# A change to a kernel

A Trainium2 kernel in Tile for eight cores. Each change is traced through the code before it is run; then its result is given, and at the end why.

## The inputs

From the reference program:

~~~python
D_MODEL = 1024
BATCH = 1
SEQ = 1024
DEPTH = 1
ATT_HEADS = 8
ATT_HEAD_DIM = 64
ATT_WIDTH = ATT_HEADS * ATT_HEAD_DIM
ATT_PATTERNS = ((128, 1), (512, 4), (2048, 16))
ATT_BLOCK = 128
SSD_HEADS = 8
SSD_HEAD_DIM = 64
SSD_WIDTH = SSD_HEADS * SSD_HEAD_DIM
SSD_GROUPS = 2
SSD_STATE = 128
SSD_CHUNK = 128
SSD_CONV_CH = SSD_WIDTH + 2 * SSD_GROUPS * SSD_STATE
DT_MIN = 0.001
DT_MAX = 0.1
LRU_WIDTH = 512
LRU_BLOCKS = 8
LRU_BLOCK_W = LRU_WIDTH // LRU_BLOCKS
LRU_C = 8.0
CONV_WIDTH = 4
D_MIX = ATT_WIDTH + SSD_WIDTH + LRU_WIDTH
IN_COLS = 3 * ATT_WIDTH + SSD_WIDTH + SSD_CONV_CH + SSD_HEADS + 2 * LRU_WIDTH
D_FF = ((8 * D_MODEL + 3 * 256 - 1) // (3 * 256)) * 256
NORM_EPS = 1e-6
SSD_NORM_EPS = 1e-5
kernel_name = 'hybrid_dilated_attn_ssd_rglru_block'
~~~

The reference program's inputs, by name, type and shape, before any split over the cores:

~~~text
x: bfloat16 [1, 1024, 1024]
norm_mix: bfloat16 [1, 1024]
w_in: bfloat16 [1, 1024, 4104]
ssd_conv_w: bfloat16 [1, 4, 1024]
ssd_conv_b: bfloat16 [1, 1024]
ssd_dt_bias: bfloat16 [1, 8]
ssd_a_log: bfloat16 [1, 8]
ssd_d: bfloat16 [1, 8]
ssd_norm: bfloat16 [1, 512]
lru_conv_w: bfloat16 [1, 4, 512]
lru_conv_b: bfloat16 [1, 512]
lru_wa: bfloat16 [1, 8, 64, 64]
lru_ba: bfloat16 [1, 512]
lru_wx: bfloat16 [1, 8, 64, 64]
lru_bx: bfloat16 [1, 512]
lru_lambda: bfloat16 [1, 512]
w_out: bfloat16 [1, 1536, 1024]
norm_ffn: bfloat16 [1, 1024]
w_gate: bfloat16 [1, 1024, 2816]
w_up: bfloat16 [1, 1024, 2816]
w_down: bfloat16 [1, 2816, 1024]
norm_final: bfloat16 [1024]
~~~

## The kernel

This version passes the check below. Parts that the changes do not touch are left out, as marked.

~~~python
import math
import ml_dtypes
import numpy as np
import concourse.bass as bass
import concourse.tile as tile
from concourse import mybir
BF = mybir.dt.bfloat16
F32 = mybir.dt.float32
ACT = mybir.ActivationFunctionType
OP = mybir.AluOpType
AX = mybir.AxisListType
ET = mybir.EngineType
GROUPS = [list(range(8))]
EIGHT = ("core_a", "core_b", "hbm")
NEG = -1.0e30
ACT_FLIPS = (6, 4, 2, 0)
def input_shard_spec():
    return {
        "lru_conv_w": (None, None, EIGHT),
        "lru_conv_b": (None, EIGHT),
        "lru_ba": (None, EIGHT),
        "lru_bx": (None, EIGHT),
# ... lines 23 to 29 left out
def _attention_bias():
    q = np.arange(128)[:, None]
    out = np.full((8, 128, 1024), NEG, np.float32)
    for d in range(8):
# ... lines 34 to 39 left out
        for h in range(8):
            slope = 2.0 ** -(h + 1)
            val = np.where(count > 0, np.log(np.maximum(count, 1)) - slope * dist, NEG)
            out[h, :, (7 - d) * 128 : (8 - d) * 128] = val
    return out
def _consts_bf16():
    out = np.zeros((128, 256), ml_dtypes.bfloat16)
    out[:, :128] = np.eye(128)
    j = np.arange(128)[:, None]
    i = np.arange(128)[None, :]
    out[:, 128:] = np.where(i >= j, 0.0, NEG)
    return out
class Plan:
    HOP = 0.2
    def __init__(self):
        self.tasks = {}
        self.credits = {}
    def task(self, name, engine, dur, deps, fn, alloc="", frees="", at=0.0):
        assert name not in self.tasks, name
        self.tasks[name] = (engine, dur, list(deps), fn, (alloc or "").split(), frees.split(), at)
    def run(self):
        tasks = self.tasks
        users = {n: [] for n in tasks}
        for n, t in tasks.items():
            for d in t[2]:
                users[d].append(n)
        rank = {}
        def longest(n):
            if n not in rank:
                rank[n] = tasks[n][1] + max([longest(u) + self.HOP for u in users[n]], default=0.0)
            return rank[n]
        for n in tasks:
            longest(n)
        done, free_at, todo = {}, {}, list(tasks)
        slots = {k: [0.0] * v for k, v in self.credits.items()}
        order = []
        while todo:
            best = None
            for n in todo:
                engine, dur, deps, _, alloc, _, at = tasks[n]
                if any(d not in done for d in deps):
                    continue
                start = max([free_at.get(engine, 0.0), at] + [done[d] + self.HOP for d in deps])
                if any(not slots[a] for a in alloc):
                    continue
                start = max([start] + [min(slots[a]) for a in alloc])
                key = (round(start / 0.15), -rank[n])
                if best is None or key < best[0]:
                    best = (key, start, n)
            assert best is not None, todo
            _, start, n = best
            engine, dur, _, fn, alloc, frees, _ = tasks[n]
            for a in alloc:
                slots[a].remove(min(slots[a]))
            done[n] = free_at[engine] = start + dur
            for kind in frees:
                slots[kind].append(done[n] + self.HOP)
            todo.remove(n)
            order.append((start, n))
            fn()
        self.order = order
def kernel(tc, ins, outs):
    nc = tc.nc
    PE, DVE, SC, POOL, SP = nc.tensor, nc.vector, nc.scalar, nc.gpsimd, nc.sync
    out = outs[0]
    c_bf = nc.inline_tensor(_consts_bf16(), name="c_bf")
    c_tri = nc.inline_tensor(np.triu(np.ones((128, 128))).astype(ml_dtypes.bfloat16), name="c_tri")
# ... lines 107 to 112 left out
    def after(one, befores):
        for before in befores:
            tc.add_manual_dep(one.ins, before.ins.name, nosync, reason="issue order")
    def act(dst, src, func, **kw):
        one = SC.activation(dst, src, func, **kw)
        after(one, act_groups[-1][:1] + (act_groups[-2] if len(act_groups) > 1 else []))
        act_groups[-1].append(one)
        return one
    def next_table(name):
        one = SC.preload_act_table_set(name)
        after(one, act_groups[-1])
        act_groups.append([one])
    w_in = ins["w_in"][0]
    main = tc.sbuf_pool(name="main", bufs=1)
    psA = tc.psum_pool(name="psA", bufs=2)
    psB = tc.psum_pool(name="psB", bufs=4)
    with main as mp, psA as pa, psB as pb:
        def bank():
            return pb.tile([128, 512], F32, name="bank", tag="bank", bufs=3)
        def bank_bf():
            return pb.tile([128, 1024], BF, name="bankb", tag="bank", bufs=3)
        def spare():
            return pb.tile([128, 512], F32, name="po", tag="po", bufs=1)
        def spare_bf():
            return pb.tile([128, 1024], BF, name="pob", tag="po", bufs=1)
        def two_banks():
            return pa.tile([128, 1024], F32, name="big", tag="big")
        x_sb = mp.tile([128, 1024], BF, name="x_sb")
        cb = mp.tile([128, 256], BF, name="cb")
        ident = cb[:, 0:128]
        maskneg = cb[:, 128:256]
        gfin = mp.tile([128, 1024], BF, name="gfin")
        nssd = mp.tile([128, 512], BF, name="nssd")
        gcol = mp.tile([128, 16], F32, name="gcol")
        mhalf = mp.tile([128, 2], F32, name="mhalf")
        tiny = mp.tile([128, 4], F32, name="tiny")
        wo = [mp.tile([128, 4, 1024], BF, name=f"wo{i}") for i in range(3)]
        fch = [(512 * i, min(512, 2816 - 512 * i)) for i in range(6)]
        wg, wu = {}, {}
        for i in range(3):
            wg[i] = mp.tile([128, 8, fch[i][1]], BF, name=f"wg{i}")
            wu[i] = mp.tile([128, 8, fch[i][1]], BF, name=f"wu{i}")
        att_r = mp.tile([128, 8, 64], BF, name="att_r")
        lru_r = mp.tile([128, 8, 64], BF, name="lru_r")
        ssd_r = mp.tile([128, 8, 64], BF, name="ssd_r")
        y_sb = mp.tile([128, 1024], BF, name="y_sb")
        p1 = tc.sbuf_pool(name="phase1", bufs=1)
        sp1 = p1.__enter__()
        xT = sp1.tile([128, 8, 1024], BF, name="xT")
        bcall = sp1.tile([128, 4, 1024], BF, name="bcall")
# ... lines 163 to 168 left out
        with cc_guard as cc:
            s_bc, s_att, s_lru, s_ssd = cc.sems
            grow = sp1.tile([16, 128], BF, name="grow")
            x_v = ins["x"][0].rearrange("(t p) f -> p t f", p=128)
            xin = []
            def load_x(n, pieces):
                xi = sp1.tile([128, 2, 1024], BF, name=f"xin{n}", tag="xin", bufs=4)
                w = 2 // pieces
                for i in range(pieces):
                    SP.dma_start(out=xi[:, i * w : i * w + w], in_=x_v[:, 2 * n + i * w : 2 * n + i * w + w, :])
                xin.append(xi)
# ... lines 180 to 187 left out
            wi = sp1.tile([128, 8, 520], BF, name="wi")
# ... lines 189 to 192 left out
            XS, GX = 257, 385
            def load_w(eng, idx, dst0, src, g, c):
                for j in range(g):
                    eng.dma_start(
                        out=wi[:, :, dst0 + j * c : dst0 + j * c + c],
                        in_=src[:, :, j, bass.ds(idx, 1), :].rearrange("p k o c -> p k (o c)"),
                    )
# ... lines 200 to 205 left out
            prow = sp1.tile([8, 128], BF, name="prow")
            prow2 = sp1.tile([16, 128], BF, name="prow2")
# ... lines 208 to 236 left out
            wax = sp1.tile([128, 2, 64], BF, name="wax")
# ... lines 238 to 240 left out
            tri = sp1.tile([128, 128], BF, name="tri")
            SP.dma_start(out=tri[:], in_=c_tri[:, :])
            bias = sp1.tile([128, 1024], F32, name="bias")
# ... lines 244 to 251 left out
            def stream_load(dst, src):
                for j in range(dst.shape[1] // 2):
                    one = SP.dma_start(out=dst[:, 2 * j : 2 * j + 2], in_=src[:, 2 * j : 2 * j + 2])
                    if len(stream) >= 3:
                        tc.add_manual_dep(one.ins, stream[-3].ins.name, dep, reason="dma window")
                    stream.append(one)
# ... lines 258 to 263 left out
            def load_ffn(i):
                f0, fn = fch[i]
                stream_load(wg[i][:], wg_v[:, :, f0 : f0 + fn])
                stream_load(wu[i][:], wu_v[:, :, f0 : f0 + fn])
            for i in range(3):
                load_ffn(i)
            def rms_scale(ss, n, inv, eps, dst):
                DVE.tensor_scalar(ss, ss, inv, eps, OP.mult, OP.add)
                POOL.tensor_tensor(dst, ss, mhalf[:, 0:n], OP.pow)
            plan = Plan()
            T = plan.task
            POOL.memset(mhalf[:], -0.5)
            DVE.memset(tiny[:, 0:1], 1.0e-18)
            DVE.memset(tiny[:, 1:2], math.log(0.5))
            DVE.memset(tiny[:, 2:3], 1.0e-6)
            DVE.memset(tiny[:, 3:4], 1.0e-5)
            xp1 = sp1.tile([128, 1028], BF, name="xp1")
            DVE.memset(xp1[:, 0:3], 0.0)
            xp2 = sp1.tile([128, 1028], BF, name="xp2")
            DVE.memset(xp2[:, 0:3], 0.0)
            qk = sp1.tile([128, 1024], BF, name="qk")
            qz = sp1.tile([128, 1024], BF, name="qz")
            POOL.memset(qz[0:64, :], 0.0)
            d0 = sp1.tile([128, 64, 8], F32, name="d0")
            DVE.memset(d0[:, :, 0], 0.0)
            sq = sp1.tile([128, 1024], BF, name="sq")
            ssx = sp1.tile([128, 8], F32, name="ssx")
            rstd = sp1.tile([128, 8], F32, name="rstd")
            rpair = sp1.tile([128, 2, 8], BF, name="rpair")
            R = sp1.tile([128, 1024], F32, name="R")
            cw1 = sp1.tile([128, 8], F32, name="cw1")
            cw = sp1.tile([128, 16], F32, name="cw")
            diag1 = sp1.tile([128, 4, 128], BF, name="diag1")
            diag2 = sp1.tile([128, 4, 64], BF, name="diag2")
            dI = sp1.tile([128, 128], BF, name="dI")
            hba = sp1.tile([128, 2], F32, name="hba")
            pt = sp1.tile([128, 8], F32, name="pt")
            c4 = sp1.tile([128, 2], F32, name="c4")
            aneg = sp1.tile([128, 1], F32, name="aneg")
            xsbc = sp1.tile([128, 1024], BF, name="xsbc")
            vz = sp1.tile([128, 8, 128], BF, name="vz")
            szn = sp1.tile([128, 8, 64], BF, name="szn")
            dtr = sp1.tile([128, 8], F32, name="dtr")
            gg = sp1.tile([128, 512], BF, name="gg")
            xc = sp1.tile([128, 512], BF, name="xc")
            tri2 = sp1.tile([128, 2, 512], F32, name="tri2", tag="xin", bufs=4)
            tr, ti = tri2[:, 0, :], tri2[:, 1, :]
            ll = sp1.tile([128, 2, 512], F32, name="ll", tag="xin", bufs=4)
            l1, l2 = ll[:, 0, :], ll[:, 1, :]
            th = sp1.tile([128, 512], F32, name="th")
            lru_s = sp1.tile([128, 8, 64], BF, name="lru_s")
            ssd_s = sp1.tile([128, 8, 64], BF, name="ssd_s")
            att_s = sp1.tile([128, 8, 64], BF, name="att_s")
            ps = {}
            def half(hf, off=0):
                return slice(off + 512 * hf, off + 512 * hf + 512)
            def gcol_in():
                ps["g"] = spare_bf()
                PE.transpose(ps["g"][:, 0:16], grow[:], ident[0:16, 0:16])
            T("tabA", "ACT", 1.3, [], lambda: next_table("natural_log_exp_and_others"))
            T("gT", "PE", 0.1, [], gcol_in, alloc="po", at=5.0)
            T("gcol", "DVE", 0.1, ["gT"], lambda: DVE.tensor_copy(gcol[:], ps["g"][:, 0:16]), frees="po")
            def x_parts(t):
                xi = xin[t // 2][:, t % 2, :]
                def tp():
                    ps["x%d" % t] = pa.tile([128, 2048], BF, name="bigb", tag="big")
                    for k in range(8):
                        PE.transpose(ps["x%d" % t][:, 128 * k : 128 * k + 128], xi[:, 128 * k : 128 * k + 128], ident)
                def ev():
                    DVE.tensor_tensor(
                        xT[:, :, 128 * t : 128 * t + 128],
                        ps["x%d" % t][:, 0:1024].rearrange("p (k r) -> p k r", k=8),
                        gcol[:, 0:8].unsqueeze(2).to_broadcast([128, 8, 128]),
                        OP.mult,
                    )
                at = (3.9, 4.7, 6.3, 6.3, 7.9, 7.9, 9.5, 9.5)[t]
                T(f"xT{t}", "PE", 0.7, ["gT"], tp, alloc="big", at=at)
                T(f"xE{t}", "DVE", 1.14, [f"xT{t}", "gcol"], ev, frees="big")
                T(
                    f"sq{t}", "ACT", 1.0, ["tabA"], lambda: act(sq[:], xi, ACT.Square, accum_out=ssx[:, t : t + 1]), at=at
                )
            for t in range(8):
                x_parts(t)
            def row_scales(hf):
                h4 = slice(4 * hf, 4 * hf + 4)
                act(rstd[:, h4], ssx[:, h4], ACT.Ln, scale=1.0 / 1024, bias=tiny[:, 2:3])
                act(rstd[:, h4], rstd[:, h4], ACT.Exp, scale=-0.5)
                act(rpair[:, 0, h4], rstd[:, h4], ACT.Copy)
            def row_low(hf):
                h4 = slice(4 * hf, 4 * hf + 4)
                POOL.tensor_tensor(rpair[:, 1, h4], rstd[:, h4], rpair[:, 0, h4], OP.subtract)
            def row_spread(hf):
                rps = ps["r%d" % hf] = spare()
                for u in range(4):
                    for v in range(2):
                        PE.matmul(
                            rps[:, 128 * u : 128 * u + 128],
                            rpair[:, v, 4 * hf + u : 4 * hf + u + 1].to_broadcast([128, 128]), ident,
                            start=v == 0, stop=v == 1,
                        )
            for hf in range(2):
# ... lines 365 to 370 left out
                )
            def columns(key, src):
                ps[key] = spare_bf()
                PE.transpose(ps[key][:, 0:16], src[:], ident[0:16, 0:16])
            def columns_small(key, src):
                ps[key] = spare_bf()
                PE.transpose(ps[key][:, 0:8], src[:], ident[0:8, 0:8])
            T("p1T", "PE", 0.1, ["gT"], lambda: columns_small("p1", prow), alloc="po", at=12.0)
            T("p1", "ACT", 0.1, ["p1T"], lambda: act(cw1[:, 0:8], ps["p1"][:, 0:8], ACT.Copy), frees="po")
            def diags1():
                for t in range(4):
                    act(diag1[:, t, :], ident, ACT.Copy, scale=cw1[:, t : t + 1])
# ... lines 383 to 385 left out
            def pool_params():
                for t in range(4):
                    POOL.tensor_scalar(
                        diag2[64:128, t, :], ident[64:128, 64:128], cw[64:128, 9 + t : 10 + t], None, OP.mult
                    )
                POOL.tensor_scalar(hba[:], cw[:, 6:8], 0.5, None, OP.mult)
            T("diag2", "POOL", 1.9, ["p2"], pool_params)
            def lam_dve():
                DVE.scalar_tensor_tensor(pt[:, 0:1], cw1[:, 5:6], -1.0, cw1[:, 5:6], OP.mult, OP.max)
                DVE.tensor_scalar(pt[:, 4:5], cw1[:, 5:6], -1.0, 0.0, OP.mult, OP.max)
            def lam_act():
                act(pt[:, 1:2], pt[:, 0:1], ACT.Exp, scale=-1.0)
                act(pt[:, 2:3], pt[:, 1:2], ACT.Ln, bias=1.0)
                act(pt[:, 3:4], cw1[:, 6:7], ACT.Exp)
            def lam_end():
                DVE.tensor_tensor(pt[:, 4:5], pt[:, 4:5], pt[:, 2:3], OP.add)
                DVE.tensor_scalar(c4[:, 0:1], pt[:, 4:5], 4.0, None, OP.mult)
                DVE.tensor_scalar(c4[:, 1:2], pt[:, 4:5], -4.0, None, OP.mult)
                DVE.tensor_scalar(aneg[:], pt[:, 3:4], -1.0, None, OP.mult)
            T("lam1", "DVE", 0.15, ["p1"], lam_dve)
            T("lam2", "ACT", 0.3, ["lam1", "tabA"], lam_act)
            T("lam3", "DVE", 0.3, ["lam2"], lam_end)
            T("dI", "POOL", 0.6, ["p2"], lambda: POOL.tensor_scalar(dI[:], ident, cw[:, 15:16], None, OP.mult))
            def project(key, c0, hf):
                pp = ps[key] = bank()
                for k in range(8):
                    PE.matmul(pp[:], wi[:, k, c0 : c0 + 128], xT[:, k, half(hf)], start=k == 0, stop=k == 7)
            def natural(a):
                pp = ps["D%d" % a] = bank()
                for b in range(2):
                    t = 2 * a + b
                    for k in range(8):
                        PE.matmul(
                            pp[:, 256 * b : 256 * b + 129], xT[:, k, 128 * t : 128 * t + 128], wi[:, k, 128:257],
                            start=k == 0, stop=k == 7,
                        )
            def natural_out(a):
                for b in range(2):
                    t = 2 * a + b
                    act(vz[:, t, :], ps["D%d" % a][:, 256 * b : 256 * b + 128], ACT.Copy, scale=rstd[:, t : t + 1])
            def dt_out(a):
                ts = slice(2 * a, 2 * a + 2)
                DVE.tensor_tensor(
                    dtr[:, ts], ps["D%d" % a][:].rearrange("p (b c) -> p b c", b=2)[:, :, 128], rstd[:, ts], OP.mult
                )
            def conv1(hf):
                pp = ps["cv%d" % hf] = bank()
                for t in range(4):
                    PE.matmul(pp[:], diag1[:, t, :], xp1[:, t + 512 * hf : t + 512 * hf + 512], start=t == 0, stop=t == 3)
            tiles = [[f"xE{t}" for t in range(4)], [f"xE{t}" for t in range(8)]]
            ctab = ["rs0", "rs1", "lam2"]
            T("tabB", "ACT", 1.3, ctab, lambda: next_table("silu_and_others"))
            for hf in range(2):
                T(f"A{hf}", "PE", 2.2, tiles[hf], lambda hf=hf: project("A%d" % hf, XS, hf), alloc="bank", at=15.0)
                T(
                    f"Ae{hf}", "DVE", 0.6, [f"A{hf}", f"R{hf}"],
                    lambda hf=hf: DVE.tensor_tensor(xp1[:, half(hf, 3)], ps["A%d" % hf][:], R[:, half(hf)], OP.mult),
                    frees="bank",
                )
            for hf in range(2):
                T(
                    f"cv{hf}", "PE", 1.1, ["diag1", f"Ae{hf}"] + (["Ae0"] if hf else []), lambda hf=hf: conv1(hf),
                    alloc="bank",
                )
                T(
                    f"cs{hf}", "ACT", 0.6, [f"cv{hf}", "tabB"],
                    lambda hf=hf: act(xsbc[:, half(hf)], ps["cv%d" % hf][:], ACT.Silu, bias=cw1[:, 4:5]), frees="bank",
                )
            def send_bc():
                cc.remote_dma_broadcast_einops(
                    bcall[:], xsbc[64:128, :], remote_sem=s_bc, repeat="R (k p) s -> S (R p) k s", sizes={"k": 4}
                )
                cc.wait_inc(s_bc, 16, acquire=[bcall[:]])
            T("bc", "POOL", 0.3, ["cs0", "cs1"], send_bc)
            for a in range(4):
                T(f"D{a}", "PE", 1.1, [f"xE{2 * a}", f"xE{2 * a + 1}"], lambda a=a: natural(a), alloc="bank", at=12.4)
                T(f"Dt{a}", "DVE", 0.1, [f"D{a}", f"rs{a // 2}"], lambda a=a: dt_out(a))
                T(f"De{a}", "ACT", 0.5, [f"D{a}", f"Dt{a}"], lambda a=a: natural_out(a), frees="bank")
            De = [f"De{a}" for a in range(4)]
            T("szn", "ACT", 0.55, De + ["tabB"], lambda: act(szn[:], vz[:, :, 64:128], ACT.Silu))
            T("dtr", "DVE", 0.07, [f"Dt{a}" for a in range(4)] + ["p2"], lambda: DVE.tensor_scalar(dtr[:], dtr[:], cw[:, 13:14], None, OP.add))
            T("tabC", "ACT", 1.3, ["cs0", "cs1", "szn"], lambda: next_table("gelu_apprx_tanh_and_others"))
            for hf in range(2):
                T(f"B{hf}", "PE", 2.1, tiles[hf], lambda hf=hf: project("B%d" % hf, GX, hf), alloc="bank", at=16.5)
                T(
                    f"Be{hf}", "DVE", 0.6, [f"B{hf}", f"R{hf}"],
                    lambda hf=hf: DVE.tensor_tensor(xp2[:, half(hf, 3)], ps["B%d" % hf][:], R[:, half(hf)], OP.mult),
                    frees="bank",
                )
                T(
                    f"gg{hf}", "ACT", 0.53, [f"Be{hf}", "tabC"],
                    lambda hf=hf: act(gg[64 * hf : 64 * hf + 64, :], xp2[0:64, half(hf, 3)], ACT.Gelu_apprx_tanh),
                )
            def qk_out(hf):
                DVE.tensor_tensor(qk[:, half(hf)], ps["C%d" % hf][:], R[:, half(hf)], OP.mult)
                DVE.tensor_scalar(qz[64:128, half(hf)], qk[0:64, half(hf)], 0.125, None, OP.mult)
            for hf in range(2):
                T(f"C{hf}", "PE", 2.1, tiles[hf], lambda hf=hf: project("C%d" % hf, 0, hf), alloc="bank", at=18.0)
                T(f"Ce{hf}", "DVE", 0.8, [f"C{hf}", f"R{hf}"], lambda hf=hf: qk_out(hf), frees="bank")
            def lru_conv():
                pcv = ps["lc"] = bank()
                for hf in range(2):
                    for t in range(4):
                        PE.matmul(
                            pcv[64 * hf : 64 * hf + 64, :], diag2[64:128, t, :],
                            xp2[64:128, t + 512 * hf : t + 512 * hf + 512], start=t == 0, stop=t == 3,
                        )
            def gates(n):
                pp = ps["gt%d" % n] = bank()
                for hf in range(2):
                    h64 = slice(64 * hf, 64 * hf + 64)
                    PE.matmul(pp[h64, :], wax[h64, n, :], xc[h64, :], start=True, stop=True)
            T("lc", "PE", 2.4, ["Be0", "Be1", "diag2"], lru_conv, alloc="bank")
            T("xc", "DVE", 0.66, ["lc", "p2"], lambda: DVE.tensor_scalar(xc[:], ps["lc"][:], cw[:, 5:6], None, OP.add), frees="bank")
            for n, dst in ((0, tr), (1, ti)):
                T(f"gt{n}", "PE", 0.5, ["xc"], lambda n=n: gates(n), alloc="bank")
                T(
                    f"tn{n}", "ACT", 0.6, [f"gt{n}", "tabC", "diag2"],
                    lambda n=n, dst=dst: act(dst[:], ps["gt%d" % n][:], ACT.Tanh, scale=0.5, bias=hba[:, n : n + 1]),
                    frees="bank",
                )
            T(
                "th", "ACT", 0.71, ["tn0", "lam3"],
                lambda: act(th[:], tr[:], ACT.Tanh, scale=c4[:, 0:1], bias=c4[:, 0:1]),
            )
            T("tabD", "ACT", 1.3, ["th", "tn1", "gg0", "gg1"], lambda: next_table("natural_log_exp_and_others"))
            a_t = sp1.tile([128, 512], F32, name="a_t")
            hs = sp1.tile([128, 512], F32, name="hs")
            hg = sp1.tile([128, 512], BF, name="hg")
            carry = sp1.tile([128, 1], F32, name="carry")
            T("ti1", "DVE", 0.6, ["tn1"], lambda: DVE.scalar_tensor_tensor(ti[:], ti[:], 1.0, xc[:], OP.add, OP.mult))
            T("l1", "ACT", 0.6, ["tabD"], lambda: act(l1[:], th[:], ACT.Ln, scale=2.0, bias=tiny[:, 0:1]))
            T("l2", "ACT", 0.53, ["tabD"], lambda: act(l2[:], th[:], ACT.Ln, bias=1.0))
            T("ls", "DVE", 0.6, ["l1", "l2"], lambda: DVE.tensor_tensor(l1[:], l1[:], l2[:], OP.subtract))
            T("at", "ACT", 0.71, ["tabD"], lambda: act(a_t[:], tr[:], ACT.Exp, scale=c4[:, 1:2], bias=c4[:, 1:2]))
            T("le", "ACT", 0.61, ["ls"], lambda: act(l2[:], l1[:], ACT.Exp, scale=0.5, bias=tiny[:, 1:2]))
            T("ti2", "DVE", 0.6, ["le", "ti1"], lambda: DVE.tensor_tensor(ti[:], ti[:], l2[:], OP.mult))
            T(
                "sc0", "DVE", 1.15, ["ti2", "at"],
                lambda: DVE.tensor_tensor_scan(hs[0:64, :], a_t[0:64, :], ti[0:64, :], 0.0, OP.mult, OP.add),
            )
            def scan1():
                DVE.tensor_copy(carry[64:128, :], hs[0:64, 511:512])
                DVE.tensor_tensor_scan(
                    hs[64:128, :], a_t[64:128, :], ti[64:128, :], carry[64:128, :], OP.mult, OP.add
                )
            T("sc1", "DVE", 1.35, ["sc0"], scan1)
            T("hg", "DVE", 0.6, ["sc1", "gg1"], lambda: DVE.tensor_tensor(hg[:], hs[:], gg[:], OP.mult))
            def hg_t():
                ps["hg"] = bank_bf()
                for b in range(4):
                    PE.transpose(ps["hg"][:, 128 * b : 128 * b + 128], hg[:, 128 * b : 128 * b + 128], ident)
            T("hT", "PE", 0.3, ["hg"], hg_t, alloc="bank")
            T(
                "lo", "DVE", 0.33, ["hT"],
                lambda: DVE.tensor_copy(
                    lru_s[:].rearrange("p (h b) c -> p b h c", h=2),
                    ps["hg"][:, 0:512].rearrange("p (b h c) -> p b h c", b=4, h=2),
                ),
                frees="bank",
            )
            T(
                "lx", "POOL", 0.3, ["lo"],
                lambda: cc.remote_dma_broadcast_einops(lru_r[:], lru_s[:], remote_sem=s_lru, rearrange="R p S f -> S p R f"),
            )
            sd = sp1.tile([128, 10, 8], F32, name="sd")
            dtv, dA, nacs, eacs, rl, dec, cdv, w2d, tmp, tmp2 = [sd[:, i, :] for i in range(10)]
            dpair = sp1.tile([128, 2, 8], BF, name="dpair")
            BT = sp1.tile([128, 1024], BF, name="BT")
            CT = sp1.tile([128, 1024], BF, name="CT")
            xnat = sp1.tile([128, 8, 64], BF, name="xnat")
            bnat = sp1.tile([128, 1024], BF, name="bnat")
            Lt = sp1.tile([128, 8, 128], BF, name="Lt")
            xdd = sp1.tile([128, 8, 64], BF, name="xdd")
            Mt = sp1.tile([128, 8, 128], BF, name="Mt")
            prev = sp1.tile([128, 64, 8], BF, name="prev")
            yt = sp1.tile([128, 8, 64], F32, name="yt")
            lnb = sp1.tile([128, 2, 8], F32, name="lnb")
            gsel = pidg // 4
            def pick_b():
                POOL.tensor_copy(BT[:], bcall[:, bass.ds(gsel, 1), :].rearrange("p o s -> p (o s)"))
            def pick_c():
                POOL.tensor_copy(CT[:], bcall[:, bass.ds(gsel + 2, 1), :].rearrange("p o s -> p (o s)"))
            T("air", "AIR", 6.0, ["bc"], lambda: None)
            T("BT", "POOL", 1.5, ["air"], pick_b)
            T("CT", "POOL", 1.5, ["air"], pick_c)
            def row_transposes(key, src):
                ps[key] = bank_bf()
                for c in range(8):
                    PE.transpose(ps[key][:, 128 * c : 128 * c + 128], src[:, 128 * c : 128 * c + 128], ident)
            T("xsT", "PE", 0.5, ["cs0", "cs1"], lambda: row_transposes("xs", xsbc), alloc="bank")
            T(
                "xnat", "ACT", 0.48, ["xsT"],
# ... lines 579 to 583 left out
            def soft():
                act(tmp, tmp, ACT.Exp, scale=-1.0)
                act(tmp, tmp, ACT.Ln, bias=1.0)
            def dt_ops():
                DVE.scalar_tensor_tensor(dtv, dtr[:], 0.0, tmp, OP.max, OP.add)
                DVE.tensor_scalar(dA, dtv, aneg[:], None, OP.mult)
                DVE.tensor_copy(dpair[:, 0, :], dA)
                DVE.tensor_tensor(dpair[:, 1, :], dA, dpair[:, 0, :], OP.subtract)
                DVE.tensor_scalar(lnb[:, 0, :], dtv, 1.0e-37, None, OP.max)
# ... lines 593 to 595 left out
            def acs():
                ps["ac"] = bank()
                for v in range(2):
                    PE.matmul(ps["ac"][:, 0:8], tri[:], dpair[:, v, :], start=v == 0, stop=v == 1)
            def acs_out():
                DVE.tensor_scalar(nacs, ps["ac"][:, 0:8], -1.0, None, OP.mult)
                DVE.tensor_tensor(lnb[:, 0, :], lnb[:, 1, :], nacs, OP.add)
# ... lines 603 to 605 left out
            def decay(hf):
                pr = ps["pr%d" % hf] = bank()
                for q in range(4):
                    c = 4 * hf + q
                    o = pr[:, 128 * q : 128 * q + 128]
                    for v in range(2):
                        PE.matmul(o, dpair[:, v, c : c + 1].to_broadcast([128, 128]), tri[:], start=v == 0, stop=False)
                    PE.matmul(o, ident, maskneg, start=False, stop=True)
            def decay_out(hf):
                for q in range(4):
                    c = 4 * hf + q
                    act(Lt[:, c, :], ps["pr%d" % hf][:, 128 * q : 128 * q + 128], ACT.Exp, bias=lnb[:, 0, c : c + 1])
            def last_rows(hf):
                DVE.tensor_copy(
                    sd[:, 4, 4 * hf : 4 * hf + 4], ps["pr%d" % hf][:].rearrange("p (c i) -> p c i", c=4)[:, :, 127]
                )
# ... lines 622 to 626 left out
            def decs():
                act(dec, tmp2, ACT.Exp)
                act(cdv, rl, ACT.Exp)
            T("d2", "ACT", 0.2, ["d1"], decs)
            def xdd_ops():
                DVE.tensor_tensor(w2d, dtv, dec, OP.mult)
                DVE.tensor_tensor(xdd[:], xnat[:], w2d.unsqueeze(2).to_broadcast([128, 8, 64]), OP.mult)
# ... lines 634 to 638 left out
            def states():
                ps["st"] = bank()
                pstv = ps["st"][:].rearrange("p (f c) -> p f c", c=8)
                DVE.memset(pstv[:, :, 0], 0.0)
                for c in range(7):
                    PE.matmul(pstv[:, :, c + 1], bnat[:, 128 * c : 128 * c + 128], xdd[:, c, :], start=True, stop=True)
            T("st", "PE", 0.5, ["xdd", "bnat"], states, alloc="bank")
            T(
                "pv", "DVE", 1.15, ["st", "d0"],
                lambda: DVE.tensor_tensor_scan(
                    prev[:].rearrange("p f c -> p (f c)"), d0[:].rearrange("p f c -> p (f c)"), ps["st"][:],
                    0.0, OP.mult, OP.add,
                ),
                frees="bank",
            )
            def gram(hf):
                pg = ps["G%d" % hf] = bank()
                for q in range(4):
                    cs = slice(128 * (4 * hf + q), 128 * (4 * hf + q) + 128)
                    PE.matmul(pg[:, 128 * q : 128 * q + 128], BT[:, cs], CT[:, cs], start=True, stop=True)
            def gram_out(hf):
                DVE.tensor_tensor(
                    Mt[:, 4 * hf : 4 * hf + 4, :].rearrange("p c i -> p (c i)"), ps["G%d" % hf][:],
                    Lt[:, 4 * hf : 4 * hf + 4, :].rearrange("p c i -> p (c i)"), OP.mult,
                )
# ... lines 664 to 666 left out
            def y_off():
                ps["yo"] = bank()
                for c in range(8):
                    PE.matmul(
                        ps["yo"][:, 64 * c : 64 * c + 64], CT[:, 128 * c : 128 * c + 128], prev[:, :, c],
                        start=True, stop=True,
                    )
            def y_diag():
                ps["yd"] = bank()
                for c in range(8):
                    o = ps["yd"][:, 64 * c : 64 * c + 64]
                    PE.matmul(o, Mt[:, c, :], xnat[:, c, :], start=True, stop=False)
                    PE.matmul(o, dI[:], xnat[:, c, :], start=False, stop=True)
            def y_scale():
                DVE.tensor_tensor(
                    yt[:], ps["yo"][:].rearrange("p (c f) -> p c f", c=8), eacs.unsqueeze(2).to_broadcast([128, 8, 64]),
                    OP.mult,
                )
            T("yd", "PE", 0.6, ["Mt0", "Mt1", "xnat", "dI"], y_diag, alloc="bank")
            T("yo", "PE", 0.4, ["pv", "CT"], y_off, alloc="bank")
            T("ys", "DVE", 0.6, ["yo", "ea"], y_scale, frees="bank")
            T(
                "ya", "DVE", 0.6, ["ys", "yd"],
                lambda: DVE.tensor_tensor(yt[:], ps["yd"][:].rearrange("p (c f) -> p c f", c=8), yt[:], OP.add),
                frees="bank",
            )
            T("yz", "DVE", 0.6, ["ya", "szn"], lambda: DVE.tensor_tensor(ssd_s[:], yt[:], szn[:], OP.mult))
            T(
                "sx", "POOL", 0.3, ["yz"],
                lambda: cc.remote_dma_broadcast_einops(ssd_r[:], ssd_s[:], remote_sem=s_ssd, rearrange="R p S f -> S p R f"),
            )
            att_pool = tc.sbuf_pool(name="attn", bufs=2)
            ap_ = att_pool.__enter__()
            negm = sp1.tile([128, 8], F32, name="negm")
            den = sp1.tile([128, 8], F32, name="den")
            rden = sp1.tile([128, 8], F32, name="rden")
            at_t = {}
            def att(n):
                nk = 128 * (n + 1)
                w = (n + 1) / 8.0
                def score():
                    ps["S%d" % n] = two_banks()
                    for c0 in range(0, nk, 512):
                        c1 = min(nk, c0 + 512)
                        PE.matmul(
                            ps["S%d" % n][:, c0:c1], qz[:, 128 * n : 128 * n + 128], qk[:, c0:c1], start=True, stop=True
                        )
                def bias_max():
                    at_t["sb", n] = ap_.tile([128, 1024], F32, name="sb")
                    DVE.tensor_tensor_reduce(
                        at_t["sb", n][:, 0:nk], ps["S%d" % n][:, 0:nk], bias[:, 1024 - nk : 1024], -1.0, 3.0e38,
                        OP.add, OP.min, negm[:, n : n + 1],
                    )
                def expo():
                    at_t["pe", n] = ap_.tile([128, 1024], BF, name="pexp")
                    act(
                        at_t["pe", n][:, 0:nk], at_t["sb", n][:, 0:nk], ACT.Exp, scale=-1.0, bias=negm[:, n : n + 1],
                        accum_out=den[:, n : n + 1],
                    )
                def flip():
                    ps["T%d" % n] = bank_bf()
                    for m in range(n + 1):
                        PE.transpose(
                            ps["T%d" % n][:, 128 * m : 128 * m + 128], at_t["pe", n][:, 128 * m : 128 * m + 128], ident
                        )
                def flip_out():
                    at_t["pT", n] = ap_.tile([128, 1024], BF, name="pT")
                    if n in ACT_FLIPS:
                        act(at_t["pT", n][:, 0:nk], ps["T%d" % n][:, 0:nk], ACT.Copy)
                    else:
                        DVE.tensor_copy(at_t["pT", n][:, 0:nk], ps["T%d" % n][:, 0:nk])
                def value():
                    ps["O%d" % n] = spare()
                    for m in range(n + 1):
                        PE.matmul(
                            ps["O%d" % n][:, 0:64], at_t["pT", n][:, 128 * m : 128 * m + 128], vz[:, m, 0:64],
                            start=m == 0, stop=m == n,
                        )
                def finish_row():
                    DVE.reciprocal(rden[:, n : n + 1], den[:, n : n + 1])
                    act(att_s[:, n, :], ps["O%d" % n][:, 0:64], ACT.Copy, scale=rden[:, n : n + 1])
                T(f"S{n}", "PE", 0.1 + 0.8 * w, ["Ce0", "Ce1"], score, alloc="big")
                T(f"Sm{n}", "DVE", 0.07 + 1.07 * w, [f"S{n}"], bias_max, frees="big", alloc="sb", at=22.0)
                T(f"Se{n}", "ACT", 0.3 + 0.85 * w, [f"Sm{n}", "tabD"], expo, alloc="pe", frees="sb")
                T(f"St{n}", "PE", 0.1 + 0.45 * w, [f"Se{n}"], flip, alloc="bank", frees="pe")
                T(
                    f"Sf{n}", "ACT" if n in ACT_FLIPS else "DVE", 0.1 + (0.9 if n in ACT_FLIPS else 1.0) * w, [f"St{n}"],
                    flip_out, alloc="pT", frees="bank",
                )
                T(f"O{n}", "PE", 0.1 + 0.3 * w, [f"Sf{n}"] + De, value, alloc="po", frees="pT")
                T(f"On{n}", "ACT", 0.3, [f"O{n}"], finish_row, frees="po")
            for n in (7, 6, 5, 4, 3, 2, 1, 0):
                att(n)
            T(
                "ax", "POOL", 0.3, [f"On{n}" for n in range(8)],
                lambda: cc.remote_dma_broadcast_einops(att_r[:], att_s[:], remote_sem=s_att, rearrange="R p S f -> S p R f"),
            )
            plan.credits = {"bank": 3, "po": 1, "big": 2, "sb": 2, "pe": 2, "pT": 2}
            with tc.manual_schedule(engines={ET.PE, ET.DVE, ET.Activation, ET.Pool}):
                plan.run()
# ... lines 767 to 769 left out
            cc.wait_inc(s_att, 16, acquire=[att_r[:]])
        p1.__exit__(None, None, None)
        with tc.sbuf_pool(name="late", bufs=1, reuse_waits="tile") as lp, tc.sbuf_pool(name="gp", bufs=2, reuse_waits="tile") as gp:
            for i in (3, 4, 5):
                wg[i] = lp.tile([128, 8, fch[i][1]], BF, name=f"wg{i}")
                wu[i] = lp.tile([128, 8, fch[i][1]], BF, name=f"wu{i}")
                load_ffn(i)
            wd = []
            for i in range(6):
                nk = 4 if i < 5 else 2
                w = lp.tile([128, nk, 1024], BF, name=f"wd{i}")
                wd.append(w)
                stream_load(w[:], wd_v[:, 4 * i : 4 * i + nk, :])
            x1 = two_banks()
            for hf in range(2):
                PE.matmul(x1[:, 512 * hf : 512 * hf + 512], ident, x_sb[:, 512 * hf : 512 * hf + 512], start=True, stop=False)
            def mix_in(src, w, last):
                ps = bank_bf()
                for k in range(4):
                    PE.transpose(ps[:, 128 * k : 128 * k + 128], src[:, 128 * k : 128 * k + 128], ident)
                mT = lp.tile([128, 512], BF, name="mT", tag="mT", bufs=3)
                SC.copy(mT[:], ps[:, 0:512])
                for k in range(4):
                    for hf in range(2):
                        PE.matmul(
                            x1[:, 512 * hf : 512 * hf + 512], mT[:, 128 * k : 128 * k + 128],
                            w[:, k, 512 * hf : 512 * hf + 512], start=False, stop=last and k == 3,
                        )
            flat = lambda t: t[:].rearrange("p r c -> p (r c)")
            ssq = lp.tile([128, 512], BF, name="ssq")
            gss = lp.tile([128, 4], F32, name="gss")
# ... lines 801 to 807 left out
            ssn = lp.tile([128, 512], BF, name="ssn")
# ... lines 809 to 814 left out
            def row_rstd(src, name):
                junk = lp.tile([128, 1024], BF, name="junk" + name)
                st = lp.tile([128, 4], F32, name="st" + name)
                SC.activation(junk[:, 0:512], src[:, 0:512], ACT.Square, accum_out=st[:, 0:1])
                SC.activation(junk[:, 512:1024], src[:, 512:1024], ACT.Square, accum_out=st[:, 1:2])
                DVE.tensor_tensor(st[:, 2:3], st[:, 0:1], st[:, 1:2], OP.add)
                rms_scale(st[:, 2:3], 1, 1.0 / 1024, 1e-6, st[:, 3:4])
                return st[:, 3:4]
            r1 = row_rstd(x1, "a")
            h2 = lp.tile([128, 1024], BF, name="h2")
# ... lines 825 to 829 left out
            h2T = lp.tile([128, 8, 128], BF, name="h2T")
# ... lines 831 to 837 left out
            for i in range(6):
# ... lines 839 to 848 left out
                sg = gp.tile([128, 512], F32, name="sg")
                act(sg[:, 0:fn], pg[:, 0:fn], ACT.Silu)
                aT = gp.tile([128, 512], BF, name="aT")
# ... lines 852 to 863 left out
            gall = lp.tile([128, 8, 1024], BF, name="gall")
# ... lines 865 to 869 left out
~~~

## The check

Each version is built for the chip and then run in the instruction-level simulator with its race detector on. The run must end, and the outputs must be finite and agree with the reference within bounds. A version can fail by a data race, a semaphore race, a deadlock, NaN or inf, wrong values, a read of memory that it has not written, or a refusal by the build. The simulator fills memory that was never written with NaN and refuses most reads of bytes that still belong to an earlier tile. Tile gives a tile its slot at its first write; tiles of one tag take their slots in the order in which the code first writes them, while other ready work may be reordered; a deadlock over slots is found when the kernel is built.

## Change 1, to the kernel above

~~~diff
--- before.py
+++ after.py
@@ -1,4 +1,5 @@
 import math
+import random
 import ml_dtypes
 import numpy as np
 import concourse.bass as bass
@@ -51,6 +52,7 @@
     return out
 class Plan:
     HOP = 0.2
+    TRIALS = 400
     def __init__(self):
         self.tasks = {}
         self.credits = {}
@@ -70,34 +72,50 @@
             return rank[n]
         for n in tasks:
             longest(n)
-        done, free_at, todo = {}, {}, list(tasks)
+        rng = random.Random(7)
+        best = None
+        for trial in range(self.TRIALS):
+            weight = {n: rank[n] * (rng.uniform(0.6, 1.4) if trial else 1.0) for n in tasks}
+            if best is not None and rng.random() < 0.7:
+                weight = {n: best[2][n] * rng.choice((1.0, 1.0, 1.0, rng.uniform(0.7, 1.4))) for n in tasks}
+            found = self.simulate(weight, users)
+            if found is not None and (best is None or found[0] < best[0]):
+                best = (found[0], found[1], weight)
+        self.end, self.order = best[0], best[1]; print("END", best[0], [(round(a,1),b) for a,b in best[1]])
+        for _, n in self.order:
+            tasks[n][3]()
+    def simulate(self, weight, users):
+        tasks = self.tasks
+        done, free_at = {}, {}
+        missing = {n: len(t[2]) for n, t in tasks.items()}
+        ready = {n: tasks[n][6] for n in tasks if not missing[n]}
         slots = {k: [0.0] * v for k, v in self.credits.items()}
         order = []
-        while todo:
+        while ready:
             best = None
-            for n in todo:
-                engine, dur, deps, _, alloc, _, at = tasks[n]
-                if any(d not in done for d in deps):
-                    continue
-                start = max([free_at.get(engine, 0.0), at] + [done[d] + self.HOP for d in deps])
-                if any(not slots[a] for a in alloc):
-                    continue
-                start = max([start] + [min(slots[a]) for a in alloc])
-                key = (round(start / 0.15), -rank[n])
+            for n, at in ready.items():
+                start = max(free_at.get(tasks[n][0], 0.0), at)
+                for a in tasks[n][4]:
+                    start = max(start, min(slots[a])) if slots[a] else 1e9
+                key = (round(start / 0.15), -weight[n])
                 if best is None or key < best[0]:
                     best = (key, start, n)
-            assert best is not None, todo
             _, start, n = best
-            engine, dur, _, fn, alloc, frees, _ = tasks[n]
+            if start >= 1e9:
+                return None
+            engine, dur, _, _, alloc, frees, _ = tasks[n]
             for a in alloc:
                 slots[a].remove(min(slots[a]))
-            done[n] = free_at[engine] = start + dur
+            end = done[n] = free_at[engine] = start + dur
             for kind in frees:
-                slots[kind].append(done[n] + self.HOP)
-            todo.remove(n)
+                slots[kind].append(end + self.HOP)
+            del ready[n]
             order.append((start, n))
-            fn()
-        self.order = order
+            for u in users[n]:
+                missing[u] -= 1
+                if not missing[u]:
+                    ready[u] = max([tasks[u][6]] + [done[d] + self.HOP for d in tasks[u][2]])
+        return max(done.values()), order
 def kernel(tc, ins, outs):
     nc = tc.nc
     PE, DVE, SC, POOL, SP = nc.tensor, nc.vector, nc.scalar, nc.gpsimd, nc.sync
@@ -305,6 +323,10 @@
             szn = sp1.tile([128, 8, 64], BF, name="szn")
             dtr = sp1.tile([128, 8], F32, name="dtr")
             gg = sp1.tile([128, 512], BF, name="gg")
+            xg = sp1.tile([128, 512], BF, name="xg")
+            gt1 = sp1.tile([128, 512], F32, name="gt1")
+            zth = sp1.tile([128, 8, 64], F32, name="zth")
+            hb1 = sp1.tile([128, 1], F32, name="hb1")
             xc = sp1.tile([128, 512], BF, name="xc")
             tri2 = sp1.tile([128, 2, 512], F32, name="tri2", tag="xin", bufs=4)
             tr, ti = tri2[:, 0, :], tri2[:, 1, :]
@@ -434,7 +456,10 @@
                     PE.matmul(pp[:], diag1[:, t, :], xp1[:, t + 512 * hf : t + 512 * hf + 512], start=t == 0, stop=t == 3)
             tiles = [[f"xE{t}" for t in range(4)], [f"xE{t}" for t in range(8)]]
             ctab = ["rs0", "rs1", "lam2"]
-            T("tabB", "ACT", 1.3, ctab, lambda: next_table("silu_and_others"))
+            T("tab0", "ACT", 1.3, ctab, lambda: next_table("exp_and_others"))
+            T("hb1", "POOL", 0.2, ["p1"], lambda: POOL.tensor_scalar(hb1[:], cw1[:, 4:5], 0.5, None, OP.mult))
+            sil = sp1.tile([128, 2, 512], F32, name="sil", tag="xin", bufs=4)
+            sih = sp1.tile([128, 2, 512], F32, name="sih", tag="xin", bufs=4)
             for hf in range(2):
                 T(f"A{hf}", "PE", 2.2, tiles[hf], lambda hf=hf: project("A%d" % hf, XS, hf), alloc="bank", at=15.0)
                 T(
@@ -448,8 +473,21 @@
                     alloc="bank",
                 )
                 T(
-                    f"cs{hf}", "ACT", 0.6, [f"cv{hf}", "tabB"],
-                    lambda hf=hf: act(xsbc[:, half(hf)], ps["cv%d" % hf][:], ACT.Silu, bias=cw1[:, 4:5]), frees="bank",
+                    f"ct{hf}", "ACT", 0.6, [f"cv{hf}", "tab0", "hb1"],
+                    lambda hf=hf: act(sil[:, hf, :], ps["cv%d" % hf][:], ACT.Tanh, scale=0.5, bias=hb1[:]),
+                )
+                T(
+                    f"ch{hf}", "DVE", 0.6, [f"cv{hf}"],
+                    lambda hf=hf: DVE.tensor_scalar(
+                        sih[:, hf, :], ps["cv%d" % hf][:], cw1[:, 4:5], 0.5, OP.add, OP.mult
+                    ),
+                )
+                T(
+                    f"cs{hf}", "DVE", 0.6, [f"ct{hf}", f"ch{hf}"],
+                    lambda hf=hf: DVE.scalar_tensor_tensor(
+                        xsbc[:, half(hf)], sil[:, hf, :], 1.0, sih[:, hf, :], OP.add, OP.mult
+                    ),
+                    frees="bank",
                 )
             def send_bc():
                 cc.remote_dma_broadcast_einops(
@@ -462,9 +500,12 @@
                 T(f"Dt{a}", "DVE", 0.1, [f"D{a}", f"rs{a // 2}"], lambda a=a: dt_out(a))
                 T(f"De{a}", "ACT", 0.5, [f"D{a}", f"Dt{a}"], lambda a=a: natural_out(a), frees="bank")
             De = [f"De{a}" for a in range(4)]
-            T("szn", "ACT", 0.55, De + ["tabB"], lambda: act(szn[:], vz[:, :, 64:128], ACT.Silu))
+            T("zt", "ACT", 0.55, De + ["tab0"], lambda: act(zth[:], vz[:, :, 64:128], ACT.Tanh, scale=0.5))
+            T(
+                "szn", "POOL", 1.0, ["zt"],
+                lambda: POOL.scalar_tensor_tensor(szn[:], zth[:], 1.0, vz[:, :, 64:128], OP.add, OP.mult),
+            )
             T("dtr", "DVE", 0.07, [f"Dt{a}" for a in range(4)] + ["p2"], lambda: DVE.tensor_scalar(dtr[:], dtr[:], cw[:, 13:14], None, OP.add))
-            T("tabC", "ACT", 1.3, ["cs0", "cs1", "szn"], lambda: next_table("gelu_apprx_tanh_and_others"))
             for hf in range(2):
                 T(f"B{hf}", "PE", 2.1, tiles[hf], lambda hf=hf: project("B%d" % hf, GX, hf), alloc="bank", at=16.5)
                 T(
@@ -473,9 +514,20 @@
                     frees="bank",
                 )
                 T(
-                    f"gg{hf}", "ACT", 0.53, [f"Be{hf}", "tabC"],
-                    lambda hf=hf: act(gg[64 * hf : 64 * hf + 64, :], xp2[0:64, half(hf, 3)], ACT.Gelu_apprx_tanh),
-                )
+                    f"xg{hf}", "POOL", 0.6, [f"Be{hf}"],
+                    lambda hf=hf: POOL.tensor_copy(xg[64 * hf : 64 * hf + 64, :], xp2[0:64, half(hf, 3)]),
+                )
+            T("g1", "POOL", 0.7, ["xg0", "xg1"], lambda: POOL.tensor_tensor(gt1[:], xg[:], xg[:], OP.mult))
+            T("g2", "POOL", 0.7, ["g1"], lambda: POOL.tensor_scalar(gt1[:], gt1[:], 0.044715, 1.0, OP.mult, OP.add))
+            T("g3", "POOL", 0.7, ["g2"], lambda: POOL.tensor_tensor(gt1[:], gt1[:], xg[:], OP.mult))
+            T(
+                "g4", "ACT", 0.6, ["g3", "tab0"],
+                lambda: act(gt1[:], gt1[:], ACT.Tanh, scale=math.sqrt(2.0 / math.pi)),
+            )
+            T(
+                "gg", "POOL", 0.7, ["g4"],
+                lambda: POOL.scalar_tensor_tensor(gg[:], gt1[:], 1.0, xg[:], OP.add, OP.mult),
+            )
             def qk_out(hf):
                 DVE.tensor_tensor(qk[:, half(hf)], ps["C%d" % hf][:], R[:, half(hf)], OP.mult)
                 DVE.tensor_scalar(qz[64:128, half(hf)], qk[0:64, half(hf)], 0.125, None, OP.mult)
@@ -500,7 +552,7 @@
             for n, dst in ((0, tr), (1, ti)):
                 T(f"gt{n}", "PE", 0.5, ["xc"], lambda n=n: gates(n), alloc="bank")
                 T(
-                    f"tn{n}", "ACT", 0.6, [f"gt{n}", "tabC", "diag2"],
+                    f"tn{n}", "ACT", 0.6, [f"gt{n}", "tab0", "diag2"],
                     lambda n=n, dst=dst: act(dst[:], ps["gt%d" % n][:], ACT.Tanh, scale=0.5, bias=hba[:, n : n + 1]),
                     frees="bank",
                 )
@@ -508,7 +560,7 @@
                 "th", "ACT", 0.71, ["tn0", "lam3"],
                 lambda: act(th[:], tr[:], ACT.Tanh, scale=c4[:, 0:1], bias=c4[:, 0:1]),
             )
-            T("tabD", "ACT", 1.3, ["th", "tn1", "gg0", "gg1"], lambda: next_table("natural_log_exp_and_others"))
+            T("tabD", "ACT", 1.3, ["th", "tn1", "g4", "ct0", "ct1", "zt"], lambda: next_table("natural_log_exp_and_others"))
             a_t = sp1.tile([128, 512], F32, name="a_t")
             hs = sp1.tile([128, 512], F32, name="hs")
             hg = sp1.tile([128, 512], BF, name="hg")
@@ -530,7 +582,10 @@
                     hs[64:128, :], a_t[64:128, :], ti[64:128, :], carry[64:128, :], OP.mult, OP.add
                 )
             T("sc1", "DVE", 1.35, ["sc0"], scan1)
-            T("hg", "DVE", 0.6, ["sc1", "gg1"], lambda: DVE.tensor_tensor(hg[:], hs[:], gg[:], OP.mult))
+            T(
+                "hg", "DVE", 0.6, ["sc1", "gg"],
+                lambda: DVE.scalar_tensor_tensor(hg[:], hs[:], 0.5, gg[:], OP.mult, OP.mult),
+            )
             def hg_t():
                 ps["hg"] = bank_bf()
                 for b in range(4):
@@ -690,7 +745,7 @@
                 lambda: DVE.tensor_tensor(yt[:], ps["yd"][:].rearrange("p (c f) -> p c f", c=8), yt[:], OP.add),
                 frees="bank",
             )
-            T("yz", "DVE", 0.6, ["ya", "szn"], lambda: DVE.tensor_tensor(ssd_s[:], yt[:], szn[:], OP.mult))
+            T("yz", "DVE", 0.6, ["ya", "szn"], lambda: DVE.scalar_tensor_tensor(ssd_s[:], yt[:], 0.5, szn[:], OP.mult, OP.mult))
             T(
                 "sx", "POOL", 0.3, ["yz"],
                 lambda: cc.remote_dma_broadcast_einops(ssd_r[:], ssd_s[:], remote_sem=s_ssd, rearrange="R p S f -> S p R f"),
@@ -743,18 +798,20 @@
                             start=m == 0, stop=m == n,
                         )
                 def finish_row():
-                    DVE.reciprocal(rden[:, n : n + 1], den[:, n : n + 1])
                     act(att_s[:, n, :], ps["O%d" % n][:, 0:64], ACT.Copy, scale=rden[:, n : n + 1])
                 T(f"S{n}", "PE", 0.1 + 0.8 * w, ["Ce0", "Ce1"], score, alloc="big")
                 T(f"Sm{n}", "DVE", 0.07 + 1.07 * w, [f"S{n}"], bias_max, frees="big", alloc="sb", at=22.0)
-                T(f"Se{n}", "ACT", 0.3 + 0.85 * w, [f"Sm{n}", "tabD"], expo, alloc="pe", frees="sb")
+                T(f"Se{n}", "ACT", 0.3 + 0.85 * w, [f"Sm{n}", "tab0"], expo, alloc="pe", frees="sb")
                 T(f"St{n}", "PE", 0.1 + 0.45 * w, [f"Se{n}"], flip, alloc="bank", frees="pe")
                 T(
                     f"Sf{n}", "ACT" if n in ACT_FLIPS else "DVE", 0.1 + (0.9 if n in ACT_FLIPS else 1.0) * w, [f"St{n}"],
                     flip_out, alloc="pT", frees="bank",
                 )
                 T(f"O{n}", "PE", 0.1 + 0.3 * w, [f"Sf{n}"] + De, value, alloc="po", frees="pT")
-                T(f"On{n}", "ACT", 0.3, [f"O{n}"], finish_row, frees="po")
+                T(
+                    f"rd{n}", "DVE", 0.07, [f"Se{n}"], lambda: DVE.reciprocal(rden[:, n : n + 1], den[:, n : n + 1])
+                )
+                T(f"On{n}", "ACT", 0.25, [f"O{n}", f"rd{n}"], finish_row, frees="po")
             for n in (7, 6, 5, 4, 3, 2, 1, 0):
                 att(n)
             T(
~~~

### Trace

1. Hunks in order.
 - `import random`, `TRIALS`; `Plan.run` becomes a seeded search over `simulate`, with every `fn` called afterwards.
 - New tiles xg, gt1, zth, hb1.
 - tabB becomes tab0 (`exp_and_others`). New sil and sih share tag "xin" (bufs=4).
 - cs{hf} splits into ct (ACT), ch (DVE) and cs (DVE) over the cv bank.
 - szn splits into zt (ACT) and a Pool `scalar_tensor_tensor`; tabC goes.
 - gg{hf} becomes xg{hf}, g1, g2, g3, g4, gg, mostly on Pool.
 - tn deps, tabD deps, and hg and yz with factor 0.5.
 - rd{n} is split out of On{n}; Se needs tab0 instead of tabD.

2. Planner. `missing` counts `t[2]`, and `users` gets one entry per dep, so repeats balance. A task enters `ready` only after its last dep. A slot is removed at choice and returned when the freeing task is chosen, so the order list puts each free before the alloc that uses it.
 With no slot, start = 1e9, and if that is the best key the trial returns None. Trial 0 uses plain ranks with the former key rule. `best[2]` is read only after `best is not None`. If all 400 trials jammed, `best[0]` would raise, but any single success suffices. The seed is fixed, so all cores trace one program.

3. Do deferred `fn` calls break names? `ps["cv0"]` is set in conv1 and read in ct0 and ch0, both later in a topological order. `at_t` behaves likewise. The rd lambda sits inside `att(n)`, so n is local. den[:, n] is written by Se{n}, rden by rd{n}, and On{n} lists rd{n}. Closed.

4. Tag "xin": four loads of [128,2,1024] bf16 = 4096 B each, then sil, sih, tri2 and ll, each 2·512·4 = 4096 B. Eight tiles over four slots means each later tile takes one load's slot.
 Can a first write come before a slot is free? Earliest is ch0 (sih): cv0 ← Ae0 ← A0 (xE0..3) and R0. R0's printed dependence is partly left out, but its data come from rpair after rs0, which reads ssx from sq0..3. By then xin0 and xin1 have had all printed readers traced.
 ct0 (sil) needs tab0 ← rs1, hence sq4..7; a second early slot exists regardless. tri2 comes at tn0, after lc ← Be1 ← all xE. ll comes after tabD. No tile of the second four waits for another's release, so no slot cycle arises.

5. The cv bank now has two readers, ACT (ct) and DVE (ch), with no dep between them. Is that a bank collision? The Trainium skill's PSUM page says even two reads from different engines on one bank and quadrant raise the error. Both instructions read one tile, `ps["cv%d"]`, and Tile's bank tracker serializes any same-bank pair of two engines within a tensor. cs frees the credit although it reads no PSUM; it depends on ct and ch, and the tile's release waits for all accessors.

6. Arithmetic of the silu. hb1 = 0.5·b, ct = tanh(0.5·cv + 0.5·b), ch = (cv + b)·0.5, cs = (ct + 1)·ch. With u = cv + b this is 0.5u(1 + tanh(u/2)) = silu(u).
 Gate z: szn = (tanh(z/2) + 1)·z, and yz multiplies by 0.5. The only printed reader of szn is yz.
 Gelu: g2 = 0.044715x² + 1, g3 times x, g4 = tanh(√(2/π)·that), gg = (1 + t)x, and hg carries 0.5. The only printed reader of gg is hg. Values agree with the removed functions to rounding.

7. Tables. Ln users before tab0: rs0, rs1 and lam2, all in `ctab`. Tanh users ct, zt, g4 and tn depend on tab0; th follows tn0. tabD lists th, tn1, g4, ct0, ct1 and zt; tn0 comes through th. So no Tanh follows tabD and no listed Ln runs between the two loads.
 Se uses Exp, which both sets have. The ScalarE page gives tanh as a member of `exp_and_others`. The task lines of `soft` (Ln) are left out; formerly its Ln could not sit under silu or gelu without a further table load, but its dep cannot be read. Copy appears in every set.

8. New names and removed waits. cw1 column 4 comes from p1; hb1 waits on p1, and ct on hb1. zth is written wholly by zt, which needs all De. xg0 and xg1 write partitions 0..63 and 64..127, so g1 sees 128 written rows. gt1 is written by g1 first.
 tabB, tabC, gg0 and gg1 no longer exist; no printed task names them. Left-out lines cannot be checked.

9. Pool to Pool. xg1 reads xp2[0:64] and writes xg[64:128], then g1 reads all 128. The GPSIMD page warns that consecutive Pool instructions are no barrier between cores. Tile owns all semaphores and tracks this RAW on xg, so that wait is Tile's to emit. g1 through g3 stay on the same partitions. Neighbours BT and CT wait on peers' bc, and bc depends only on cs0 and cs1, which need from Pool only hb1 and the scale, parameter work; no cross-core cycle appears.

10. Operand legality. Every operand of the new Pool calls (zth, vz, szn, xg, xp2, gt1, gg, hb1, cw1) is SBUF. The change's two-input instructions on DVE start at partition 0 on both inputs. Is `POOL.scalar_tensor_tensor` a legal Pool instruction? DVE uses that form already, and Pool uses tensor_scalar and tensor_tensor; the Trainium skill does not say for this form on Pool. It stays a risk.

11. Space, printed tiles in bytes per partition.
 - Main: 5720 small and x, 24576 wo, 49152 wg/wu, 3072 received, 2048 y_sb = 84568.
 - Phase 1 to bias: 16384 + 8192 + 16384 + 8320 + 4096 + 1280 = 54656.
 - xp1 through att_s: 30756. a_t, hs, hg, carry: 5124. sd through lnb: 15776. negm, den, rden: 96.
 - Attention pool: 2·(4096 + 2048 + 2048) = 16384.
 - Sum 207360; rounding small tiles to 32 adds 192: 207552.
 - New: 1024 + 2048 + 2048 + 32 = 5152. Total 212704.
 The SBUF page gives 224 − 16 = about 208 KiB, about 212,800 bytes. That leaves about 100 bytes. It fits if left-out lines allocate nothing; sil and sih cost nothing through the shared tag. Placing them there keeps the sum under the limit, but an unseen small tile could break it.

12. Weighing. No data race, stale read or wrong formula was found. The riskiest new access is the double read of the cv bank, closed by both readers using one tile `ps["cv%d"]` and by Tile's ordering. Remaining doubt is at the build: about 100 bytes of slack and the Pool `scalar_tensor_tensor`. Neither shows a definite fault in the printed lines, so a pass is forecast, with a build refusal as the main alternative.

Verdict before the run: it passes the check (chance of passing: 62 in 100).

### Result

The version was refused by the build.

~~~text
ValueError: I-562: Engine Pool is invalid for TensorScalarPtr instruction. Must be DVE. A scalar_tensor_tensor runs only on the Vector engine (DVE), and the compiler refuses the program. Use nc.vector.scalar_tensor_tensor
~~~

## Trying a fix

Step 10 left `POOL.scalar_tensor_tensor` as a risk; I-562 confirms it: engine Pool is invalid, and the instruction must be DVE. Two tasks added or rewritten by change 1 carry the form, `szn` and `gg`. Both calls and both engine labels have to move, so that the planner books the right engine.

~~~diff
--- before.py
+++ after.py
@@ -503,6 +503,6 @@
             T("zt", "ACT", 0.55, De + ["tab0"], lambda: act(zth[:], vz[:, :, 64:128], ACT.Tanh, scale=0.5))
             T(
-                "szn", "POOL", 1.0, ["zt"],
-                lambda: POOL.scalar_tensor_tensor(szn[:], zth[:], 1.0, vz[:, :, 64:128], OP.add, OP.mult),
+                "szn", "DVE", 0.6, ["zt"],
+                lambda: DVE.scalar_tensor_tensor(szn[:], zth[:], 1.0, vz[:, :, 64:128], OP.add, OP.mult),
             )
             T("dtr", "DVE", 0.07, [f"Dt{a}" for a in range(4)] + ["p2"], lambda: DVE.tensor_scalar(dtr[:], dtr[:], cw[:, 13:14], None, OP.add))
@@ -526,6 +526,6 @@
             )
             T(
-                "gg", "POOL", 0.7, ["g4"],
-                lambda: POOL.scalar_tensor_tensor(gg[:], gt1[:], 1.0, xg[:], OP.add, OP.mult),
+                "gg", "DVE", 0.6, ["g4"],
+                lambda: DVE.scalar_tensor_tensor(gg[:], gt1[:], 1.0, xg[:], OP.add, OP.mult),
             )
             def qk_out(hf):
~~~

No `scalar_tensor_tensor` remains on Pool in the printed lines. Both moved calls take two SBUF inputs that start at partition 0, and their values and dependencies stay the same. The new engine labels change the planned order, but every dependence and credit still binds. The refusal may have hidden a second fault: the traced sum of 212704 bytes leaves about 100 of about 212,800, and a left-out tile could exceed that. A pass is more likely than not. Chance of passing: 66 in 100.

The patched version passed the check.

The pass confirms that the two Pool `scalar_tensor_tensor` calls were the fault; the patched version was not run on a chip. The patch cures the fault for the check, but gives up Pool as the place of two products. The message forces only the calls to move. The labels feed the planner alone, so that they "have to move" is not shown, and no run tested the calls without them.

## Why change 1 failed

The rule that decides comes from the message: a `scalar_tensor_tensor` is accepted by the build on DVE alone. The engine is fixed by the call, so either line is enough for a refusal; no operand value, slot or order enters, and which of the two was caught is not shown. Before change 1, ScalarE computed these two activations as Silu and Gelu_apprx_tanh, and no printed Pool line held the form.

On a chip. The build refuses this version, so no program exists and nothing reaches a chip.

The trace in hindsight. Step 10 reached the exact place, asked whether the form is legal on Pool and left it as a risk; step 12 then ranked a pass above it. Its statement that neither doubt shows a definite fault in the printed lines is false for the Pool form: the two printed calls are the fault. The presence of tensor_scalar and tensor_tensor on Pool was set beside a third form that neither vouches for. In the first kernel every printed `scalar_tensor_tensor` is on DVE ("lam1", "ti1", `dt_ops`), while Pool is printed with memset, tensor_copy, tensor_scalar, tensor_tensor and the broadcasts. Two new lines thus rested on a form with no printed precedent there.

Step 12 spoke of about 100 bytes of slack. Step 11's total covers printed tiles only. The patched version adds no tile and passes, so the doubt did not materialise. Step 9 is right that "xg1" feeds "g1" across Q7 cores and that Tile owns the wait.

To carry over. When a change puts elementwise work on Pool, check each instruction form against those the passing kernel issues there; a form without a precedent is not thereby wrong, but it is unproven. A `scalar_tensor_tensor` must be on DVE, while `tensor_scalar` followed by `tensor_tensor`, as in "g2" and "g3", was accepted on Pool here.
